# A change to a kernel

A Trainium2 kernel in raw Bass. Each change is traced through the code before it is run; then its result is given, and at the end why.

## The inputs

From the reference program:

~~~python
D_MODEL = 1024
BATCH = 1
SEQ = 512
DEPTH = 2
CTX_LEN = 256
GRID_W = 64
N_POOL_GROUPS = 4
POOL_GROUP = 128
POOL_WIDTH = N_POOL_GROUPS * POOL_GROUP
POOL_WINDOWS = (2, 4, 8, 16)
GLA_HEADS = 4
GLA_DK = 64
GLA_DV = 128
GLA_KW = GLA_HEADS * GLA_DK
GLA_VW = GLA_HEADS * GLA_DV
GATE_RANK = 16
GATE_TAU = 16.0
CHUNK = 64
D_FF = 2816
N_MOD = 9
EPS = 1e-6
OFF_K = 0
OFF_V = OFF_K + GLA_KW
OFF_AF = OFF_V + GLA_VW
OFF_AB = OFF_AF + GATE_RANK
OFF_Q = OFF_AB + GATE_RANK
OFF_R = OFF_Q + GLA_KW
OFF_POOL = OFF_R + GLA_VW
OFF_GP = OFF_POOL + POOL_WIDTH
OFF_GG = OFF_GP + D_MODEL
IN_COLS = OFF_GG + D_MODEL
kernel_name = "hybrid_pool_gla_macaron_dit"
_drawn_inputs = setup_inputs
def setup_inputs(seed: int = 0) -> dict:
    key = jax.random.key(seed)
    ks = jax.random.split(key, 24)
    f32 = jnp.float32
    L = DEPTH
    def nrm(k, shape, fan):
        return jax.random.normal(k, shape, f32) * (fan ** -0.5)
    def near_one(k, shape):
        return 1.0 + 0.02 * jax.random.normal(k, shape, f32)
    def small(k, shape, s):
        return s * jax.random.normal(k, shape, f32)
    return {
        "x": jax.random.normal(ks[0], (BATCH, SEQ, D_MODEL), f32),
        "c": jax.random.normal(ks[1], (BATCH, D_MODEL), f32),
        "ctx": jax.random.normal(ks[2], (BATCH, CTX_LEN, D_MODEL), f32),
        "c_ctx": jax.random.normal(ks[3], (D_MODEL,), f32),
        "w_mod": nrm(ks[4], (L, D_MODEL, N_MOD * D_MODEL), D_MODEL),
        "b_mod": small(ks[5], (L, N_MOD * D_MODEL), 0.02),
        "norm_w": near_one(ks[6], (L, 3, D_MODEL)),
        "ffn1_up": nrm(ks[7], (L, D_MODEL, 2 * D_FF), D_MODEL),
        "ffn1_down": nrm(ks[8], (L, D_FF, D_MODEL), D_FF),
        "w_in": nrm(ks[9], (L, D_MODEL, IN_COLS), D_MODEL),
        "w_af_up": nrm(ks[10], (L, GATE_RANK, GLA_KW), GATE_RANK),
        "b_af": small(ks[11], (L, GLA_KW), 0.1),
        "w_ab_up": nrm(ks[12], (L, GATE_RANK, GLA_KW), GATE_RANK),
        "b_ab": small(ks[13], (L, GLA_KW), 0.1),
        "gla_norm_w": near_one(ks[14], (L, GLA_DV)),
        "pool_w": nrm(ks[15], (L, N_POOL_GROUPS, POOL_GROUP, POOL_GROUP), POOL_GROUP),
        "pool_scale": near_one(ks[16], (L, POOL_WIDTH)),
        "w_br_pool": nrm(ks[17], (L, POOL_WIDTH, D_MODEL), POOL_WIDTH),
        "w_br_gla": nrm(ks[18], (L, GLA_VW, D_MODEL), GLA_VW),
        "w_out": nrm(ks[19], (L, D_MODEL, D_MODEL), D_MODEL),
        "ffn2_up": nrm(ks[20], (L, D_MODEL, 2 * D_FF), D_MODEL),
        "ffn2_down": nrm(ks[21], (L, D_FF, D_MODEL), D_FF),
        "final_norm_w": near_one(ks[22], (D_MODEL,)),
    }
def setup_inputs(seed=0):
    import zlib
    import numpy as np
    out = dict(_drawn_inputs(seed))
    spreads = {}
    factors = {'b_af': 3.124, 'b_ab': 3.597, 'gla_norm_w': 8.0, 'pool_scale': 6.014, 'final_norm_w': 2.82}
    for name, (base, spread) in spreads.items():
        noise = np.random.default_rng([zlib.crc32(name.encode()), seed]).standard_normal(out[name].shape)
        drawn = base * np.exp(spread * noise) if base else spread * noise
        out[name] = __import__('jax').numpy.asarray(drawn.astype(out[name].dtype))
    for name, factor in factors.items():
        out[name] = (out[name] * factor).astype(out[name].dtype)
    return out
~~~

## The kernel

This version passes the check below. Parts that the changes do not touch are left out, as marked.

~~~python
from contextlib import ExitStack
import numpy as np
import concourse.bass as bass
from concourse import mybir
P = 128
D = 1024
SEQ = 512
CTX = 256
NT = SEQ + CTX
DEPTH = 2
GRID_W = 64
GRID_H = SEQ // GRID_W
WINDOWS = (2, 4, 8, 16)
HEADS = 4
DK = 64
DV = 128
KW = HEADS * DK
# ... lines 18 to 37 left out
MODC = N_MOD * DC
# ... lines 39 to 45 left out
JOB_COLS = 2 * 2 * P // BLK
# ... lines 47 to 103 left out
    two = lambda what, off, i: [(what, off + (2 * i + s) * P, P, 2 * i + s) for s in range(2)]
    return [two("k", OFF_K, 0), [("a", OFF_AF, 2 * RANK, 0)], two("q", OFF_Q, 0), two("v", OFF_V, 0), two("v", OFF_V, 1)]
def fill_units():
    two = lambda what, off: [(what, off + i * P, P, i) for i in range(4)]
# ... lines 108 to 120 left out
def gla_slot(l, kind, pr=0, i=0):
# ... lines 122 to 140 left out
def build(nc, t):
    plan = make_plan()
    ctx = ExitStack()
    def sem(name):
        return ctx.enter_context(nc.semaphore(name))
    def sb(name, shape, dt=F32):
        return ctx.enter_context(nc.sbuf_tensor(name, shape, dt))
# ... lines 148 to 155 left out
    masks = sb("masks", [P, 2, 2 * P], U8)
# ... lines 157 to 162 left out
    class Layout:
        def __init__(self):
            self.stack, self.n = ExitStack(), 0
        def __call__(self, name, shape, dt=F32):
            return self.stack.enter_context(nc.sbuf_tensor(name, shape, dt))
# ... lines 168 to 214 left out
    qbd = lay("qbd", [P, 2, 2, NT])
# ... lines 216 to 220 left out
    kt = lay("kt", [P, 2, NT])
    att = lay("att", [P, 2, 2 * P])
# ... lines 223 to 249 left out
    ps = ctx.enter_context(nc.psum_tensor("ps", [P, 8 * 512], F32))
    def bank(b, c0=0, n=512):
        return ps[:, 512 * b + c0:512 * b + c0 + n]
    def pair_ps(b, s, part, rows=P):
        t0, n = part
        c = 512 * (3 * b + s) if t0 == 0 else 512 * (3 * b + 2) + CTX * s
        return ps[0:rows, c:c + n]
# ... lines 257 to 314 left out
    prep_ready = sem("prep_ready")
# ... lines 316 to 321 left out
    att_ready = sem("att_ready")
# ... lines 323 to 357 left out
    def at_least(eng, s, value):
        if not isinstance(value, int) or value > 0:
            eng.wait_ge(s, value)
# ... lines 361 to 363 left out
    def first_mod_ps(j):
        b = FIRST_BANKS[(j - VEC_JOBS) // 2]
        return ps[0:2, 512 * b + 2 * P * (j % 2):512 * b + 2 * P * (j % 2 + 1)]
    class Steps:
        def __init__(self, eng, s):
            self.eng, self.s, self.n = eng, s, 0
        def link(self, ins):
            self.n += 1
            ins.then_inc(self.s, 1)
            self.eng.wait_ge(self.s, self.n)
# ... lines 374 to 387 left out
    def following(ph):
        nxt = plan[plan.index(ph) + 1]
        return nxt, {"proj": 1}.get(nxt["kind"], 2 * nxt["ffn"])
    def norm_parts(nxt):
        before = plan[plan.index(nxt) - 1] if nxt is not plan[0] else nxt
# ... lines 393 to 412 left out
    def fill_ps(j, part):
        return bank((3, 5)[j % 2]) if part[0] == 0 else bank(7 if j == FILL - 1 else (4, 2)[j % 2], 0, CTX)
# ... lines 415 to 423 left out
    def jobs_pending(ph):
        before = plan[plan.index(ph) - 1] if ph is not plan[0] else ph
        return before if before["jobs"] and ph is not plan[0] else None
    def batches_before(ph):
        return sum(1 for p in plan[:plan.index(ph)] if p["jobs"])
# ... lines 429 to 445 left out
                    job, g = UNIT_JOBS[unit - u0]
                    if job == "z":
                        z_products(pe, l, p0, g)
                    else:
                        transpose_v(pe, l, p0, g)
                unit += 1
    def z_products(pe, l, p0, g):
        pr, d = g // 2, g % 2
        at_least(pe, misc_free, MISC * l + g)
        pe.wait_ge(pair_free, p0 + 2)
        pe.wait_ge(s_mix, 16 * 4 * (l + 1))
        for t0, c in BOTH:
            mm = nc.tensor.matmul(ps[:, 3072 + t0:3072 + t0 + c], wup[0:2 * RANK, d, pr * P:(pr + 1) * P],
                                  alow[0:2 * RANK, t0:t0 + c], start=True, stop=True)
        mm.then_inc(misc_ready, 1)
    def transpose_v(pe, l, p0, g):
        pe.wait_ge(misc_free, MISC * l + 4 + g)
        pe.wait_ge(pair_free, p0 + 4 + g // 2)
        for b in range(NBLK):
            mm = nc.tensor.transpose(bank(6, b * P, P), vf[:, g % 2, b * P:(b + 1) * P], ident[:])
        mm.then_inc(misc_ready, 1)
    def pool_ps(g):
        return 3 if g % 2 == 0 else 5
    def pool_products(pe, l, p0, g):
        if g == 0:
            pe.wait_ge(fill_free, (FILL - 1) * (l + 1))
        if g == 1:
            pe.wait_ge(pair_free, p0)
        pe.wait_ge(pooled, 4 * l + g + 1)
        pe.wait_ge(s_poolw, 16 * (l + 1))
        pe.wait_ge(misc_free, MISC * l + 8 + max(0, g - 1))
        for t0, c in parts_of("proj", l, "u"):
            mm = nc.tensor.matmul(ps[:, 512 * pool_ps(g) + t0:512 * pool_ps(g) + t0 + c], poolw[:, g, :],
                                  u[:, g, t0:t0 + c], start=True, stop=True)
        mm.then_inc(misc_ready, 1)
    def fill_tensor(pe, l, u0, p0, unit_products):
        gla = gla_tensor(pe, l, p0)
        due = next(gla)
        def between(slot):
            nonlocal due
            while due <= slot:
                due = next(gla, NEVER)
        for j, (what, _, _, _) in enumerate(fill_units()):
            unit = u0 + AHEAD + j
            if j < 2:
                pe.wait_ge(pair_free, p0 + 4 + j)
            else:
                pe.wait_ge(fill_free, (FILL - 1) * l + j - 1)
            outs = [(pt, fill_ps(j, pt)) for pt in parts_of("proj", l, what)]
            mm = unit_products(unit, unit % 2, DC, hhi, hlo, outs, None, lambda slot: between(SLOTS * j + slot))
            mm.then_inc(w_used, 1)
        between(NEVER - 1)
    def o_before(l, pr):
        return 2 * sum(blocks(i) for i in range(l)) + pr * blocks(l)
    def kend(pr):
        return bsum[:, 0:2, :] if pr else kend0
    def kend_bank(pr, i):
        return 1 if pr else (0, 1, 6, 7)[i]
    def gla_tensor(pe, l, p0):
        nb = blocks(l)
        def transpose_kend(pr, i):
            d, half = KEND_ORDER[i]
            pe.wait_ge(kend_ready, 4 * l + 2 * pr + d + 1)
            if pr:
                pe.wait_ge(kpad_ready, 8 * l + 4 * pr + i)
            for b in range(NBLK // 2):
                t0 = (3 * half + b) * P
                mm = nc.tensor.transpose(bank(kend_bank(pr, i), b * P, P), kend(pr)[:, d, t0:t0 + P], ident[:])
            mm.then_inc(kend_t, 1)
        def kv_products(pr, s):
            kv0 = (2 * l + pr) * KV_STEPS
            at_least(pe, kv_used, kv0 + s - 1)
            for d, order in enumerate((FWD, BWD)):
                c = order[s]
                for h in range(2):
                    r = slice(h * DK, (h + 1) * DK)
                    mm = nc.tensor.matmul(bank(s % 2, d * DV, DV)[r], kpad[:, d, c // 2, c % 2, r],
                                          vt[:, c // 2, (2 * pr + h) * DV:(2 * pr + h + 1) * DV], start=True, stop=True)
# ... lines 524 to 535 stand in the diff
            pe.wait_ge(att_ready, ob + b + 1)
            at_least(pe, o_used, ob + b)
            o = bank(0, 0, 2 * P)
            terms = [(o[:, h * P:(h + 1) * P], vt[:, b, (2 * pr + h) * DV:(2 * pr + h + 1) * DV],
                      att[:, b % 2, h * P:(h + 1) * P]) for h in range(2)]
            for half in range(2):
                c = 2 * b + half
                for d, order in enumerate((FWD, BWD)):
                    if c != order[0]:
                        terms.append((o.rearrange("p (h c) -> p h c", h=2)[:, :, half * CHUNK:(half + 1) * CHUNK],
                                      states[:, d, c, :],
                                      qbd[:, d, :, c * CHUNK:(c + 1) * CHUNK]))
            for n, (out, lhsT, rhs) in enumerate(terms):
                mm = nc.tensor.matmul(out, lhsT, rhs, start=(n == 0), stop=(n == len(terms) - 1),
                                      skip_group_check=True)
            mm.then_inc(o_ready, 1)
        def variances(h):
            pe.wait_ge(osq_ready, 4 * l + h + 1)
            for b in range(nb):
                mm = nc.tensor.matmul(bank(1, h * NBLK + b, 1), osq[:, h, b * P:(b + 1) * P], ones[:, 0:1],
                                      start=True, stop=True)
            if h == HEADS - 1:
                mm.then_inc(ovar_ready, 1)
        for i in range(4):
            yield gla_slot(l, "kend", 0, i)
            if i == 0:
                pe.wait_ge(pair_free, p0 + 5)
            if i == 2:
                pe.wait_ge(misc_free, MISC * l + 6)
            transpose_kend(0, i)
        for pr in range(2):
            for s in range(KV_STEPS):
                yield gla_slot(l, "kv", pr, s)
                if s == 0:
                    pe.wait_ge(kpad_ready, 8 * l + 4 * pr + 2)
                    pe.wait_ge(misc_free, MISC * l + 6 + 2 * pr)
                    pe.wait_ge(kpad_zero, l + 1)
                    at_least(pe, o_used, o_before(l, pr))
                if s == 2:
                    pe.wait_ge(kpad_ready, 8 * l + 4 * pr + 4)
# ... lines 576 to 585 stand in the diff
                    pe.wait_ge(kv_used, (2 * l + pr + 1) * KV_STEPS)
                outputs(pr, b)
                if b + 2 < nb:
                    yield gla_slot(l, "o", pr, b + 0.5)
                    scores(pr, b + 2)
                for i in range(4):
                    if pr == 0 and b <= 1 + i / 2 < b + 1:
                        yield gla_slot(l, "kend", 1, i)
                        transpose_kend(1, i)
                if pr == 1 and b in (2, 3):
                    yield gla_slot(l, "var", 1, b - 2)
                    variances(b - 2)
        for h in (2, 3):
            yield gla_slot(l, "var", 1, h)
            variances(h)
    def onorm_ps(h, buf):
        c = 3072 if h in (0, 3) else 1536 * (1 - buf) + NT * (h - 1)
        return ps[:, c:c + NT]
    def onorm_tensor(pe, l, buf, heads):
        pe.wait_ge(orec_ready, l + 1)
        for h in heads:
            if h == 3:
                pe.wait_ge(oy_ready, 4 * l + 1)
            for b in range(blocks(l)):
                mm = nc.tensor.transpose(onorm_ps(h, buf)[:, b * P:(b + 1) * P],
                                         tok[:, h * NBLK + b:h * NBLK + b + 1].to_broadcast([P, P]), ident[:])
            mm.then_inc(obc_ready, 1)
    def gates_steps(pe, l, p0, buf, unit, slot):
        if unit == 0 and slot in (1, 4, 7, 10):
            pool_products(pe, l, p0, (1, 4, 7, 10).index(slot))
        if unit == 1 and slot == 1:
            pe.wait_ge(misc_free, MISC * (l + 1))
            onorm_tensor(pe, l, buf, (0, 1, 2))
        if unit == 1 and slot == 9:
            onorm_tensor(pe, l, buf, (3,))
    def w_load_count(unit, slot4):
        return 4 * unit + (16 - 4 * slot4)
    def proj_scalar(act, steps, l, u0, p0, split_hi):
        unit = 0
        for n, units in enumerate(proj_pairs()):
            buf = (p0 + n) % 2
            for s, (what, _, _, _) in enumerate(units):
                if unit:
                    split_hi(u0 + unit + 1, (u0 + unit + 1) % 4, (u0 + unit + 1) % 2)
                if what in "ka" and s == len(units) - 1:
                    act.wait_ge(w_used, u0 + unit + 1)
                    act.wait_ge(pair_free, p0 + n)
                    for i, (_, _, m, idx) in enumerate(units):
                        for pt in parts_of("proj", l, what):
                            t0, c = pt
                            dst = alow[0:m, t0:t0 + c] if what == "a" else kq[:, idx, t0:t0 + c]
                            ins = nc.scalar.activation(dst, pair_ps(buf, i, pt, m), ACT.Copy)
                    ins.then_inc(pair_free, 1)
                job, g = UNIT_JOBS.get(unit, ("", 0))
                if job == "z":
                    row = (ROW_BAF, ROW_BAB)[g % 2] + g // 2
                    act.wait_ge(misc_ready, MISC * l + g + 1)
                    at_least(act, b_ready, 4 * l + g)
                    nc.scalar.activation(z[:, 0, :], ps[:, 3072:3072 + NT], ACT.Abs,
                                         bias=vecs[:, l, row:row + 1]).then_inc(z_abs, 1)
                    act.wait_ge(z_abs, 4 * l + g + 1)
                    if g == 0:
                        nc.scalar.preload_act_table_set("natural_log_exp_and_others")
                    steps.link(nc.scalar.activation(z[:, 0, :], z[:, 0, :], ACT.Exp, scale=-1.0))
                    nc.scalar.activation(z[:, 0, :], z[:, 0, :], ACT.Ln, bias=1.0).then_inc(z_log, 1)
                unit += 1
    def gla_scalar(act, steps, l, u0, p0, split_hi):
        nb = blocks(l)
        c = nb * P
        fill, done = fill_units(), 0
        def fill_to(slot):
            nonlocal done
            while done < FILL and SLOTS * (done + 1) + 1 <= slot:
                j = done
                unit = u0 + AHEAD + j + 2
                split_hi(unit, unit % 4, unit % 2)
                what, _, _, idx = fill[j]
# ... lines 663 to 678 left out
        def key_factors(pr):
            for d in range(2):
                nc.scalar.activation(kt[:, d, :], bsum[:, 2 * pr + d, :], ACT.Exp, scale=-1.0 / TAU).then_inc(ekt_ready, 1)
        def query_factors(pr):
            for d in range(2):
                for h in range(2):
                    r = slice(h * DK, (h + 1) * DK)
                    ins = nc.scalar.activation(qbd[r, d, h, 0:c], bsum[r, 2 * pr + d, 0:c], ACT.Exp, scale=1.0 / TAU)
                ins.then_inc(eq_ready, 1)
        def pad_kend(pr, i):
            d, half = KEND_ORDER[i]
            act.wait_ge(kend_t, 8 * l + 4 * pr + i + 1)
            src = bank(kend_bank(pr, i), 0, NT // 2).rearrange("p (b n) -> p b n", b=NBLK // 2)
            blk = slice(3 * half, 3 * half + 3)
# ... lines 693 to 708 left out
        for pr in range(2):
            ob = o_before(l, pr)
            for b in range(nb):
# ... lines 712 to 716 left out
                act.wait_ge(o_ready, ob + b + 1)
                nc.scalar.activation(kq[:, pr:pr + 3:2, b * P:(b + 1) * P],
                                     bank(0, 0, 2 * P).rearrange("p (h n) -> p h n", h=2), ACT.Copy).then_inc(o_used, 1)
# ... lines 720 to 722 left out
                if pr == 1 and b == 0:
                    act.wait_ge(o_used, ob)
# ... lines 725 to 734 left out
        src = bank(1, 0, HEADS * NBLK).rearrange("p (h b) -> p h b", h=HEADS)[:, :, 0:nb]
# ... lines 736 to 738 left out
    def gates_ahead_scalar(act, l, split_branch):
        c = blocks(l) * P
        for g in range(4):
            act.wait_ge(misc_ready, MISC * l + 9 + g)
            nc.scalar.activation(yphi[:, g * NT:g * NT + c], ps[:, 512 * pool_ps(g):512 * pool_ps(g) + c], ACT.Copy,
# ... lines 744 to 751 left out
    def proj_vector(dve, steps, l, u0, p0, split_lo):
        nc.vector.memset(wup[:], 0.0).then_inc(set_up, 1)
        unit = 0
        for n, units in enumerate(proj_pairs()):
            buf = (p0 + n) % 2
            for s, (what, _, _, idx) in enumerate(units):
# ... lines 758 to 762 left out
                if what in "qv" and s == len(units) - 1:
                    dve.wait_ge(w_used, u0 + unit + 1)
                    dve.wait_ge(pair_free, p0 + n)
                    if what == "v":
                        at_least(dve, misc_ready, MISC * l + 3 + idx)
                    for i, (_, _, m, k) in enumerate(units):
                        for pt in parts_of("proj", l, what):
                            t0, c = pt
                            dst = kq[:, 2 + k, t0:t0 + c] if what == "q" else vf[:, i, t0:t0 + c]
                            ins = nc.vector.tensor_scalar(dst, pair_ps(buf, i, pt), DK ** -0.5 if what == "q" else 1.0,
                                                          None, ALU.mult)
                    ins.then_inc(pair_free, 1)
                job, g = UNIT_JOBS.get(unit, ("", 0))
                if job == "z":
                    d = g % 2
                    row = (ROW_BAF, ROW_BAB)[d] + g // 2
                    dve.wait_ge(z_abs, 4 * l + g + 1)
                    nc.vector.tensor_scalar(z[:, 1, :], ps[:, 3072:3072 + NT], vecs[:, l, row:row + 1], 0.0,
                                            ALU.add, ALU.min).then_inc(misc_free, 1)
                    dve.wait_ge(z_log, 4 * l + g + 1)
                    dve.wait_ge(misc_free, MISC * l + g + 1)
                    steps.link(nc.vector.tensor_tensor(z[:, 1, :], z[:, 1, :], z[:, 0, :], ALU.subtract))
                    if g == 0:
                        dve.wait_ge(s_mix, 16 * 4 * (l + 1))
                    if d == 0:
                        nc.vector.tensor_tensor_scan(bsum[:, g, :], reset[:], z[:, 1, :], 0.0, ALU.mult,
                                                     ALU.add).then_inc(b_ready, 1)
                    else:
                        steps.link(nc.vector.tensor_tensor_scan(z[:, 2, :], reset[:], z[:, 1, :], 0.0, ALU.mult, ALU.add))
                        zc = z[:, 2, :].rearrange("p (n c) -> p n c", c=CHUNK)
                        steps.link(nc.vector.tensor_tensor(
                            z[:, 0, :].rearrange("p (n c) -> p n c", c=CHUNK),
                            zc[:, :, CHUNK - 1:CHUNK].to_broadcast([P, NCH, CHUNK]), zc, ALU.subtract))
                        nc.vector.tensor_tensor(bsum[:, g, :], z[:, 0, :], z[:, 1, :], ALU.add).then_inc(b_ready, 1)
                elif job == "vt":
                    if g == 0:
                        to_end(dve, l, 0)
                    else:
                        scale_kend(dve, l, 0)
                    copy_v(dve, l, g)
                unit += 1
    def copy_v(dve, l, g):
        dve.wait_ge(misc_ready, MISC * l + 5 + g)
        nc.vector.tensor_copy(vt[:, :, g * DV:(g + 1) * DV],
                              bank(6, 0, NT).rearrange("p (b n) -> p b n", b=NBLK)).then_inc(misc_free, 1)
    def to_end(dve, l, pr):
        dve.wait_ge(b_ready, 4 * l + 2 * pr + 2)
        if pr:
            dve.wait_ge(eq_ready, 4 * l + 2)
        for d in range(2):
            b = bsum[:, 2 * pr + d, :].rearrange("p (n c) -> p n c", c=CHUNK)
            e = (CHUNK - 1, 0)[d]
            nc.vector.tensor_tensor(kend(pr)[:, d, :].rearrange("p (n c) -> p n c", c=CHUNK),
                                    b[:, :, e:e + 1].to_broadcast([P, NCH, CHUNK]), b, ALU.subtract).then_inc(d_ready, 1)
    def scale_kend(dve, l, pr):
        for d in range(2):
            dve.wait_ge(eend_ready, 4 * l + 2 * pr + d + 1)
            nc.vector.tensor_tensor(kend(pr)[:, d, :], kq[:, pr, :], kend(pr)[:, d, :], ALU.mult).then_inc(kend_ready, 1)
    def scale_queries(dve, l, pr, d, h):
        c = blocks(l) * P
        dve.wait_ge(eq_ready, 4 * l + 2 * pr + d + 1)
        r = slice(h * DK, (h + 1) * DK)
        ins = nc.vector.tensor_tensor(qbd[r, d, h, 0:c], kq[r, 2 + pr, 0:c], qbd[r, d, h, 0:c], ALU.mult)
        if h:
            ins.then_inc(prep_ready, 1)
    def gla_vector(dve, steps, l, u0, split_lo):
        nb = blocks(l)
        done = 0
        def fill_to(slot):
            nonlocal done
            while done < FILL and SLOTS * (done + 1) + 1 <= slot:
                unit = u0 + AHEAD + done + 2
                split_lo(unit, unit % 4, unit % 2)
                done += 1
        def scale_keys(pr, d):
            dve.wait_ge(ekt_ready, 4 * l + 2 * pr + d + 1)
            nc.vector.tensor_tensor(kt[:, d, :], kq[:, pr, :], kt[:, d, :], ALU.mult)
        def mask_scores(pr, b):
# ... lines 841 to 849 stand in the diff
            if s:
                dve.wait_ge(kv_used, kv0 + s)
            for d, order in enumerate((FWD, BWD)):
                ch, nxt = order[s], order[s + 1]
                kv = bank(s % 2, d * DV, DV)
                if s == 0:
                    ins = nc.vector.tensor_copy(states[:, d, nxt, :], kv)
                else:
                    ins = nc.vector.scalar_tensor_tensor(
                        out=states[:, d, nxt, :], in0=states[:, d, ch, :], scalar=dec[:, d, ch:ch + 1],
                        in1=kv, op0=ALU.mult, op1=ALU.add)
            ins.then_inc(kv_used, 1)
        unit = u0 + AHEAD + 1
        split_lo(unit, unit % 4, unit % 2)
        scale_keys(0, 0)
        scale_queries(dve, l, 0, 1, 0)
        scale_queries(dve, l, 0, 1, 1)
        dve.wait_ge(dec_ready, 2 * l + 1)
        for s in range(KV_STEPS):
            fill_to(gla_slot(l, "kv", 0, s))
            state_step(0, s)
            if s == 1:
# ... lines 872 to 879 stand in the diff
            mask_scores(0, b)
            if b == 2:
                scale_kend(dve, l, 1)
        fill_to(gla_slot(l, "o", 0, nb - 1))
        dve.wait_ge(o_ready, o_before(l, 0) + nb)
        dve.wait_ge(dec_ready, 2 * l + 2)
        for s in range(KV_STEPS):
            fill_to(gla_slot(l, "kv", 1, s))
            state_step(1, s)
            if s in (1, 2):
                scale_keys(1, s - 1)
            if 3 <= s <= 6:
                scale_queries(dve, l, 1, (s - 3) // 2, (s - 3) % 2)
            if s == 8:
                mask_scores(1, 0)
        mask_scores(1, 1)
        for b in range(2, nb):
            fill_to(gla_slot(l, "o", 1, b - 1.5))
            mask_scores(1, b)
        fill_to(gla_slot(l, "var", 1, HEADS - 1))
        dve.wait_ge(ostd_ready, l + 1)
        v = tok[:].rearrange("p (h b) -> p h b", h=HEADS)[:, :, 0:nb]
        nc.vector.reciprocal(v, v).then_inc(orec_ready, 1)
        fill_to(NEVER)
    def gates_ahead_vector(dve, l, buf, split_branch):
        c = blocks(l) * P
        for g in range(4):
            dve.wait_ge(yp_hi, 4 * l + g + 1)
            nc.vector.scalar_tensor_tensor(
                out=yplo[:, g * NT:g * NT + c], in0=ps[:, 512 * pool_ps(g):512 * pool_ps(g) + c],
                scalar=vecs[:, l, ROW_PS + g:ROW_PS + g + 1], in1=yphi[:, g * NT:g * NT + c].bitcast(F32),
                op0=ALU.mult, op1=ALU.subtract).then_inc(misc_free, 1)
        split_branch()
        for h in range(HEADS):
            dve.wait_ge(obc_ready, 4 * l + (1, 3, 3, 4)[h])
            dve.wait_ge(oscaled, 4 * l + h + 1)
            nc.vector.scalar_tensor_tensor(
                out=kq[:, h // 2 + 2 * (h % 2), 0:c], in0=onorm_ps(h, buf)[:, 0:c], scalar=vecs[:, l, ROW_GN:ROW_GN + 1],
                in1=bsum[:, h, 0:c], op0=ALU.mult, op1=ALU.mult).then_inc(oy_ready, 1)
            if h:
                split_output(dve, l, h - 1, c)
        split_output(dve, l, HEADS - 1, c)
    def split_output(dve, l, h, c):
        dve.wait_ge(yghi_ready, 4 * l + h + 1)
        nc.vector.tensor_tensor(yglo[:, h * NT:h * NT + c], kq[:, h // 2 + 2 * (h % 2), 0:c],
                                yghi[:, h * NT:h * NT + c].bitcast(F32), ALU.subtract).then_inc(yg_ready, 1)
    with ctx:
        block = ctx.enter_context(nc.Block())
        @block.sync
        def _(sp):
            wm = [t["w_mod"][l].rearrange("(c p) n -> p c n", p=P) for l in range(DEPTH)]
            def load_mod(job, layer, buf, unit):
                at_least(sp, w_used, unit)
                if isinstance(job, int) and job < START_JOBS + 2:
                    sp.wait_ge(mod_done, START_JOBS)
                else:
                    sp.wait_ge(mod_step, DC * 2 * (job - START_JOBS - 1))
                sp.dma_start(modraw[:, buf], wm[layer][:, :, ds((job - layer * MODJ) * 2 * P, 2 * P)]
                             ).then_inc(mod_loaded[buf], 16)
            def load_unit(unit, slot, src, k, cols=P):
                at_least(sp, lo_split, unit - 3)
                sp.dma_start(wraw[:, slot, 0:k, 0:cols], src).then_inc(w_loaded[slot], 16)
            for l in range(DEPTH):
                for name, row in (("b_mod", ROW_BMOD), ("norm_w", ROW_NORM), ("b_af", ROW_BAF),
                                  ("b_ab", ROW_BAB), ("gla_norm_w", ROW_GN), ("pool_scale", ROW_PS)):
                    src = t[name][l]
                    src = src.rearrange("a (r q) -> (a r) q", q=P) if len(src.shape) == 2 else \
                        src.rearrange("(r q) -> r q", q=P)
                    sp.dma_start(vrow[row:row + src.shape[0], l, :], src).then_inc(s_rows, 16)
            sp.dma_start(vrow[ROW_X1:ROW_X1 + DC, 0, :], t["c"][0].rearrange("(r q) -> r q", q=P)).then_inc(s_rows, 16)
            sp.dma_start(vrow[ROW_X2:ROW_X2 + DC, 0, :], t["c_ctx"].rearrange("(r q) -> r q", q=P)).then_inc(s_rows, 16)
            sp.dma_start(vrow[ROW_X1:ROW_X1 + DC, 1, :], t["final_norm_w"].rearrange("(r q) -> r q", q=P)).then_inc(s_rows, 16)
            for j in FIRST_ORDER:
                sp.dma_start(first_mod_columns(j), wm[0][:, :, j * 2 * P:(j + 1) * 2 * P]).then_inc(first_loaded[j], 16)
            for ph in plan:
                l, kind, u0, j0 = ph["layer"], ph["kind"], ph["unit"], ph["job"]
                f0, fk = THIRDS[ph["third"]]
# ... lines 957 to 1012 left out
        def _(pe):
# ... lines 1014 to 1059 left out
            def norm_sum(parts, used, squares):
                blocks_in = [b for pt in parts for b in part_blocks(pt)]
                pe.wait_ge(sq_used, used)
                for j in range(SQ_ADDED - 1, DC):
                    if j >= SQ_ADDED:
                        pe.wait_ge(sq_ready, squares - DC + j + 1)
                    for b in blocks_in:
                        src = (ssq if j < SQ_ADDED else sq[:, j % 2])[:, b * P:(b + 1) * P]
                        mm = nc.tensor.matmul(bank(7, 256 + b, 1), src, ones[:, 0:1],
# ... lines 1069 to 1073 left out
            def norm_spread(n, parts, jobs):
                pe.wait_ge(mod_done, jobs)
                pe.wait_ge(rec_ready, n + 1)
                for pt in parts:
                    for b in part_blocks(pt):
                        mm = nc.tensor.transpose(bank(6, b * P, P), tok[:, b:b + 1].to_broadcast([P, P]), ident[:])
                mm.then_inc(bc_ready, 1)
            def mod_sums(ph):
                n0, n1 = jobs_of(ph)
                pe.wait_ge(mod_reduced, n1 - START_JOBS)
                at = plan.index(ph) % 2, n0 - ph["job"], n1 - ph["job"]
                for q in range(P // BLK):
                    mm = nc.tensor.matmul(bank(6, 0, 4 * (n1 - n0))[BLK * q:BLK * (q + 1)], fold[:],
                                          mred[:, at[0], at[1]:at[2], q:JOB_COLS:P // BLK], start=True, stop=True)
# ... lines 1088 to 1090 left out
            for l in range(DEPTH):
                mm = nc.tensor.transpose(bank(7, l * P, ROWS[l]), vrow[0:ROWS[l], l, :], ident[0:ROWS[l], 0:ROWS[l]])
# ... lines 1093 to 1095 left out
            for j in range(DC):
                at_least(pe, xt_used, j - 1)
                for b in range(NBLK):
                    mm = nc.tensor.transpose(bank(2 * (j % 2), b * P, P), xrow[:, b, j * P:(j + 1) * P], ident[:])
# ... lines 1100 to 1111 left out
            def transpose_first_mod(i):
                pe.wait_ge(first_row, i + 1)
                for b in range(4 * i, 4 * i + 4):
                    mm = nc.tensor.transpose(bank(5, 2 * b, 2), mod_row[0:2, b * P:(b + 1) * P], ident[0:2, 0:2])
                mm.then_inc(first_t, 1)
            def first_sums(i):
                pe.wait_ge(first_step, 2 * DC * (i + 1))
                for j in (2 * i, 2 * i + 1):
                    for c in range(2):
                        for h in range(2):
                            mm = nc.tensor.matmul(bank(5, P + 4 * j + 2 * c + h, 1), first_acc[:, j, c, h * P:(h + 1) * P],
# ... lines 1123 to 1129 left out
            for b in range(NBLK):
                mm = nc.tensor.transpose(bank(6, b * P, P), tok[:, b:b + 1].to_broadcast([P, P]), ident[:])
# ... lines 1132 to 1150 left out
            def products_ahead(ph, s, part, kk):
# ... lines 1152 to 1154 left out
                o = bank(3 * (p % 2) + s % 2, 0, n)
                first = part is ph["ahead"][0]
                if first:
                    at_least(pe, pair_free, p - 1)
# ... lines 1159 to 1180 left out
            for n_ph, ph in enumerate(plan):
# ... lines 1182 to 1190 left out
                for a, b, jobs in segments(ph):
                    def body(i, jobs=jobs):
                        for h in range(2):
                            pair, buf = p0 + 2 * i + h, (p0 + h) % 2
                            at_least(pe, pair_free, pair - 1)
# ... lines 1196 to 1236 left out
            for j in range(DC):
                pe.wait_ge(ht_ready, h_base(3 * DEPTH) + j + 1)
                at_least(pe, out_row, j - 1)
                for b in range(XBLK):
                    mm = nc.tensor.transpose(bank(j % 2, b * P, P), htmp[:, j % 2, b * P:(b + 1) * P], ident[:])
                mm.then_inc(out_t, 1)
        @block.scalar
        def _(act):
            steps = Steps(act, act_step)
            def split_hi(unit, slot4, slot2, used=None):
                act.wait_ge(w_loaded[slot4], w_load_count(unit, slot4))
                at_least(act, w_used, unit - 1 if used is None else used)
# ... lines 1249 to 1269 left out
            def tail(ph):
# ... lines 1271 to 1276 left out
                nxt = plan[plan.index(ph) + 1]
# ... lines 1278 to 1292 left out
            def squares(n, j, parts):
                at_least(act, sq_used, SQ_ADDED * n + j - 1)
# ... lines 1295 to 1297 left out
            def root(n, parts):
                act.wait_ge(var_ready, n + 1)
                b, nb = parts[0][0] // P, sum(pt[1] for pt in parts) // P
                nc.scalar.activation(tok[:, b:b + nb], bank(7, 256 + b, nb), ACT.Sqrt, bias=eps[:, 0:1],
# ... lines 1302 to 1325 left out
            for j in range(DC):
                act.wait_ge(xt_ready, j + 1)
                nc.scalar.activation(x[:, j * NT:(j + 1) * NT], bank(2 * (j % 2), 0, NT), ACT.Copy).then_inc(xt_used, 1)
# ... lines 1329 to 1336 left out
            for n_ph, ph in enumerate(plan):
# ... lines 1338 to 1340 left out
                if kind == "proj":
                    proj_scalar(act, steps, l, u0, p0, split_hi)
                    gla_scalar(act, steps, l, u0, p0, split_hi)
# ... lines 1344 to 1391 left out
            for j in range(DC):
                act.wait_ge(out_t, j + 1)
                nc.scalar.activation(orow[:, :, j * P:(j + 1) * P], bank(j % 2).rearrange("p (b n) -> p b n", b=XBLK),
                                     ACT.Copy).then_inc(out_row, 1)
        @block.vector
        def _(dve):
            steps = Steps(dve, dve_step)
# ... lines 1399 to 1402 left out
            def mod_accumulate(job, buf, ks):
                if ks[0] == 0:
                    dve.wait_ge(mod_loaded[buf], 8 * job + (16 - 8 * buf - 8 * START_JOBS))
                for k in ks:
                    for c in range(2):
# ... lines 1408 to 1410 left out
                        else:
                            dve.wait_ge(mod_step, 2 * DC * (job - START_JOBS) + 2 * k - 1 + c)
                            ins = nc.vector.scalar_tensor_tensor(
# ... lines 1414 to 1417 left out
            def mod_reduce(ph, job, buf, i, h):
# ... lines 1419 to 1421 left out
                at = JOB_COLS * (8 * (plan.index(ph) % 2) + h)
                nc.vector.tensor_reduce(mred[:].rearrange("p a j n -> p (a j n)")[:, ds(2 * JOB_COLS * i + at, JOB_COLS)],
                                        htmp[:, 0, 0:4 * P].rearrange("p (j n) -> p j n", n=BLK),
                                        mybir.AxisListType.X, ALU.add).then_inc(mod_reduced, 1)
            def mod_finish(ph):
# ... lines 1427 to 1429 left out
                sums = bank(6, 0, 4 * (n1 - n0)).rearrange("p (j c h) -> p j c h", c=2, h=2)
                row = ROW_BMOD + 2 * (n0 - layer * MODJ)
                for c in range(2):
                    at = c * DEPTH * MODC + 2 * n0
                    ins = nc.vector.tensor_tensor(
                        modv[:, at:at + 2 * (n1 - n0)].rearrange("p (j h) -> p j h", h=2), sums[:, :, c, :],
# ... lines 1436 to 1441 left out
            def first_accumulate(i):
# ... lines 1443 to 1445 left out
                for k in range(DC):
                    if i == 1 and k == DC // 2:
                        reciprocals(0, BOTH)
                    for c in range(2):
# ... lines 1450 to 1453 left out
                        else:
                            dve.wait_ge(first_step, 2 * DC * i + 2 * k - 1 + c)
                            ins = nc.vector.scalar_tensor_tensor(out=acc, in0=columns[:, :, k, :], scalar=scalar, in1=acc,
                                                                 op0=ALU.mult, op1=ALU.add)
                        ins.then_inc(first_step, 1)
            def first_modulation():
                first_accumulate(0)
                first_accumulate(1)
                for i in range(2):
                    dve.wait_ge(mod_sum, 4 * i + 4)
                    nc.vector.tensor_copy(mod_row[0:2, 4 * i * P:4 * (i + 1) * P],
                                          ps[0:2, 512 * FIRST_BANKS[i]:512 * (FIRST_BANKS[i] + 1)]
# ... lines 1466 to 1471 left out
                for e in range(2):
                    at = e * DEPTH * MODC
                    nc.vector.tensor_tensor(
                        modv[:, at:at + n].rearrange("p (j h) -> p j h", h=2),
                        bank(5, P, 2 * n).rearrange("p (j c h) -> p j c h", c=2, h=2)[:, :, e, :],
                        vecs[:, 0, ROW_BMOD:ROW_BMOD + n].rearrange("p (j h) -> p j h", h=2), ALU.add)
                    ins = nc.vector.tensor_tensor(
                        modv[:, at + n:at + 2 * START_JOBS],
                        bank(5, 0, 2 * n).rearrange("p (n c) -> p n c", c=2)[:, :, e],
                        vecs[:, 0, ROW_BMOD + n:ROW_BMOD + 2 * START_JOBS], ALU.add)
                ins.then_inc(mod_done, START_JOBS)
            def amplitudes(l, which):
                dve.wait_ge(mod_done, mod_needed(l, 3 * which + 2))
                for e in range(2):
                    sc = e * DEPTH * MODC + l * MODC + (3 * which + 1) * DC
                    steps.link(nc.vector.scalar_tensor_tensor(
# ... lines 1488 to 1514 left out
            def norm_chunk(ph, i):
                nxt, which = following(ph)
                norm_step(i, 3 * nxt["layer"] + which, nxt["layer"], which, norm_parts(nxt), h_row,
                          ps[:, 3072:3072 + NT])
# ... lines 1519 to 1524 left out
            def update_ahead(ph, s, half):
# ... lines 1526 to 1532 left out
                nc.vector.scalar_tensor_tensor(
                    out=x[:, n * NT + t0:n * NT + t0 + m], in0=bank(3 * (p % 2) + s % 2, 0, m),
# ... lines 1535 to 1569 left out
            steps.link(nc.vector.tensor_tensor(fold[:], ident[:, 0:BLK], ident[:, BLK:2 * BLK], ALU.add))
            for q in (2, 3):
                steps.link(nc.vector.tensor_tensor(fold[:], fold[:], ident[:, BLK * q:BLK * (q + 1)], ALU.add))
            dve.wait_ge(vec_t, 1)
            for l in range(DEPTH):
                ins = nc.vector.tensor_copy(vecs[:, l, 0:ROWS[l]], bank(7, l * P, ROWS[l]))
# ... lines 1576 to 1578 left out
            nc.vector.tensor_copy(masks[:].rearrange("p d n -> p (d n)"), mrow[:])
# ... lines 1580 to 1583 left out
            for i in range(2 * DC + 1):
                norm_step(i, 0, 0, 0, BOTH, h_row, ps[:, 3072:3072 + NT])
            for n_ph, ph in enumerate(plan):
# ... lines 1587 to 1589 left out
                if kind == "proj":
                    proj_vector(dve, steps, l, u0, p0, split_lo)
                    gla_vector(dve, steps, l, u0, split_lo)
                    continue
                def make_gates(kind=kind, l=l, ph=ph):
                    w = {"out": 5}.get(kind, 2 + 6 * ph["ffn"])
                    dve.wait_ge(mod_done, mod_needed(l, w + 1))
                    for e in range(2):
                        g0 = e * DEPTH * MODC + l * MODC + w * DC
                        steps.link(nc.vector.tensor_scalar(gate[:, e * DC:(e + 1) * DC], modv[:, g0:g0 + DC],
# ... lines 1600 to 1605 left out
                for a, b, jobs in segments(ph):
                    def body(i, jobs=jobs):
                        for h in range(2):
# ... lines 1609 to 1626 left out
                            if kind == "up":
                                dve.wait_ge(silu_done, s0 + 2 * i + h + 1)
                                at_least(dve, m_ready, m0 + 2 * i + h - 1)
                                for pt in parts:
                                    ins = nc.vector.tensor_tensor(mtmp[:, h, pt[0]:pt[0] + pt[1]], pair_ps(buf, 1, pt),
# ... lines 1632 to 1637 left out
                            elif kind in ("down", "out"):
                                dve.wait_ge(w_used, unit + 2)
                                for s in range(2):
                                    n = 4 * i + 2 * h + s
                                    for t0, m in parts:
                                        e = cond_of((t0, m))
                                        ins = nc.vector.scalar_tensor_tensor(
# ... lines 1645 to 1650 left out
                            else:
                                dve.wait_ge(w_used, unit + 2)
                                dve.wait_ge(pair_free, pair)
                                for s in range(2):
                                    for t0, m in parts:
                                        v = mf[:, s, ds(i * NT + t0, m)]
                                        ins = nc.vector.tensor_tensor(v, pair_ps(buf, s, (t0, m)), v, ALU.mult)
# ... lines 1658 to 1670 left out
            for j in range(DC):
                at_least(dve, out_t, j - 1)
                nc.vector.scalar_tensor_tensor(out=htmp[:, j % 2, 0:SEQ], in0=x[:, j * NT:j * NT + SEQ],
                                               scalar=vecs[:, 1, ROW_X1 + j:ROW_X1 + j + 1], in1=ps[:, 3072:3072 + SEQ],
                                               op0=ALU.mult, op1=ALU.mult).then_inc(ht_ready, 1)
        @block.gpsimd
        def _(pool):
            steps = Steps(pool, pool_step)
            def add_squares(j, parts, squares, used):
                t0, c = parts[0][0], sum(pt[1] for pt in parts)
                pool.wait_ge(sq_ready, squares)
                at_least(pool, sq_used, used - 1)
                nc.gpsimd.tensor_tensor(ssq[:, t0:t0 + c], ssq[:, t0:t0 + c], sq[:, j % 2, t0:t0 + c],
                                        ALU.add).then_inc(sq_used, 1)
            def odd_chunks(a, parts):
                for i in range(1, 2 * DC, 2):
                    e, j = divmod(i, DC)
                    t0, m = parts[e]
                    col = slice(j * NT + t0, j * NT + t0 + m)
# ... lines 1690 to 1693 left out
            def windows(n, w, rows):
# ... lines 1695 to 1697 left out
                while k < w:
                    m = n + w - 2 * k
                    steps.link(nc.gpsimd.tensor_tensor(view(1 - i, 0, m), view(i, 0, m), view(i, k, k + m), ALU.add))
                    i, k = 1 - i, 2 * k
                return view(i, 0, n), view(1 - i, 0, n)
            def pad_edges(n, w, rows):
                v = padded[0][:, 0:rows * (n + w)].rearrange("p (r c) -> p r c", c=n + w)
                steps.link(nc.gpsimd.memset(v[:, :, 0:w // 2], 0.0))
                steps.link(nc.gpsimd.memset(v[:, :, n + w // 2:n + w], 0.0))
                return v[:, :, w // 2:n + w // 2]
            def pool_groups(l, p0):
                pool.wait_ge(s_mix, 16 * 4 * (l + 1))
                pool.wait_ge(misc_ready, MISC * l + 8)
                for g, w in enumerate(WINDOWS):
                    pool.wait_ge(fill_free, (FILL - 1) * l + g + 1)
                    src = u[:, g, :]
                    if w // 2 >= GRID_H:
                        rows, n = 1, SEQ // 2
                        steps.link(nc.gpsimd.tensor_tensor(racc[:, 0:n], src[:, 0:n], src[:, n:2 * n], ALU.add))
                        while n > GRID_W:
                            n //= 2
                            steps.link(nc.gpsimd.tensor_tensor(racc[:, 0:n], racc[:, 0:n], racc[:, n:2 * n], ALU.add))
                    else:
                        rows = GRID_H
                        steps.link(nc.gpsimd.tensor_copy(racc[:, 0:GRID_W], src[:, 0:GRID_W]))
                        steps.link(nc.gpsimd.tensor_tensor(racc[:, GRID_W:], src[:, GRID_W:SEQ],
                                                           src[:, 0:SEQ - GRID_W], ALU.add))
                        for o in range(-(w // 2), w // 2):
                            if o not in (-1, 0):
                                a, b = max(0, -o) * GRID_W, (GRID_H - max(0, o)) * GRID_W
                                steps.link(nc.gpsimd.tensor_tensor(racc[:, a:b], racc[:, a:b],
                                                                   src[:, a + o * GRID_W:b + o * GRID_W], ALU.add))
                    inner = pad_edges(GRID_W, w, rows)
                    steps.link(nc.gpsimd.tensor_tensor(
# ... lines 1732 to 1734 left out
                    steps.link(nc.gpsimd.tensor_tensor(
# ... lines 1736 to 1739 left out
                    ins = nc.gpsimd.tensor_tensor(tokens, free, tokens, ALU.subtract)
                    if l < DEPTH - 1:
                        steps.link(ins)
                        inner = pad_edges(CTX, w, 1)
                        steps.link(nc.gpsimd.tensor_copy(inner, src[:, None, SEQ:NT]))
                        sums, free = windows(CTX, w, 1)
                        half = GRID_W // 2
                        for a, b, rec in ((0, half, recs[:, g, None, GRID_H:GRID_H + half]),
# ... lines 1748 to 1750 left out
                            steps.link(nc.gpsimd.tensor_tensor(free[:, :, a:b], sums[:, :, a:b], rec, ALU.mult))
                        ins = nc.gpsimd.tensor_tensor(src[:, None, SEQ:NT], free, src[:, None, SEQ:NT], ALU.subtract)
                    ins.then_inc(pooled, 1)
                    pool.wait_ge(pooled, 4 * l + g + 1)
            def clear_squares(n):
                at_least(pool, var_ready, n)
                steps.link(nc.gpsimd.memset(ssq[:], 0.0))
# ... lines 1758 to 1761 left out
            for ph in plan:
                l, kind, u0, p0 = ph["layer"], ph["kind"], ph["unit"], ph["pair"]
                if kind == "proj":
                    if l == 0:
                        steps.link(nc.gpsimd.memset(att[:], 0.0))
                    pool.wait_ge(misc_ready, MISC * l + 4)
                    pool.wait_ge(b_ready, 4 * (l + 1))
                    steps.link(nc.gpsimd.memset(qbd[DK:P, :, 0, :], 0.0))
                    nc.gpsimd.memset(qbd[0:DK, :, 1, :], 0.0).then_inc(qbd_zero, 1)
                    pool.wait_ge(qbd_zero, l + 1)
                    steps.link(nc.gpsimd.memset(kpad[CHUNK:P, :, :, 0, :], 0.0))
# ... lines 1773 to 1802 left out
    same = source // CHUNK == target // CHUNK
# ... lines 1804 to 1829 left out
~~~

## The check

Each version is built for the chip and then run in the instruction-level simulator with its race detector on. The run must end, and the outputs must be finite and agree with the reference within bounds. A version can fail by a data race, a semaphore race, a deadlock, NaN or inf, wrong values, a read of memory that it has not written, or a refusal by the build. The simulator fills memory that was never written with NaN and refuses most reads of bytes that still belong to an earlier tile.

## Change 1, to the kernel above

~~~diff
--- before.py
+++ after.py
@@ -524,12 +524,14 @@
             mm.then_inc(kv_ready, 1)
         def scores(pr, b):
             ob = o_before(l, pr)
-            at_least(pe, att_ready, ob + b - 1)
+            at_least(pe, att_ready, ob + b)
             if b == 0:
                 pe.wait_ge(prep_ready, 4 * l + 2 * pr + 2)
             for d in range(2):
-                mm = nc.tensor.matmul(bank(6 + b % 2, d * 2 * P, 2 * P), kt[:, d, b * P:(b + 1) * P],
-                                      qbd[:, d, :, b * P:(b + 1) * P], start=True, stop=True)
+                for h in range(2):
+                    r = slice(h * DK, (h + 1) * DK)
+                    mm = nc.tensor.matmul(bank(6 + h, d * P, P), kt[r, d, b * P:(b + 1) * P],
+                                          qbd[r, d, h, b * P:(b + 1) * P], start=True, stop=True)
             mm.then_inc(s_ready, 1)
         def outputs(pr, b):
             ob = o_before(l, pr)
@@ -576,10 +578,10 @@
                 kv_products(pr, s)
                 if pr == 0 and s in (2, 3):
                     transpose_v(pe, l, p0, s)
-                if s in ((4, 5), (7, 9))[pr]:
+                if s in ((4, 6), (7, 9))[pr]:
                     if pr == 0 and s == 4:
                         pe.wait_ge(misc_free, MISC * l + 8)
-                    scores(pr, ((4, 5), (7, 9))[pr].index(s))
+                    scores(pr, ((4, 6), (7, 9))[pr].index(s))
             for b in range(nb):
                 yield gla_slot(l, "o", pr, b)
                 if b == 0:
@@ -841,9 +843,14 @@
             ob = o_before(l, pr)
             dve.wait_ge(s_ready, ob + b + 1)
             at_least(dve, o_ready, ob + b - 1)
-            steps.link(nc.vector.copy_predicated(att[:, b % 2, :], masks[:, 0, :], bank(6 + b % 2, 0, 2 * P)))
-            nc.vector.copy_predicated(att[:, b % 2, :], masks[:, 1, :],
-                                      bank(6 + b % 2, 2 * P, 2 * P)).then_inc(att_ready, 1)
+            by_head = lambda v: v.rearrange("p (h n) -> p h n", h=2)
+            for d in range(2):
+                at = d * P
+                ins = nc.vector.copy_predicated(by_head(att[:, b % 2, :]), by_head(masks[:, d, :]),
+                                                by_head(ps[:, 3072:4096])[:, :, at:at + P])
+                if d == 0:
+                    steps.link(ins)
+            ins.then_inc(att_ready, 1)
         def state_step(pr, s):
             kv0 = (2 * l + pr) * KV_STEPS
             dve.wait_ge(kv_ready, kv0 + s + 1)
@@ -872,8 +879,8 @@
                 scale_keys(0, 1)
             if s in (2, 3):
                 copy_v(dve, l, s)
-            if s in (5, 6):
-                mask_scores(0, s - 5)
+            if s in (5, 7):
+                mask_scores(0, s // 2 - 2)
         to_end(dve, l, 1)
         for b in range(2, nb):
             fill_to(gla_slot(l, "o", 0, b - 1.5))
~~~

### Trace

1. Hunks in order.
 - `scores` wait: `att_ready` threshold goes from `ob + b - 1` to `ob + b`.
 - `scores` body: two K=128, N=256 matmuls into bank `6 + b % 2` become four K=64, N=128 matmuls, head h into bank `6 + h`, columns `d * P`; reads `kt[r]`, `qbd[r, d, h]`.
 - `gla_tensor`: for pair 0 the second `scores` call moves from s=5 to s=6.
 - `mask_scores`: two `copy_predicated` over 3-D views of `att`, `masks` and `ps[:, 3072:4096]`; touches `act`-side nothing, `att_ready` and the DVE step semaphore.
 - `gla_vector`: `mask_scores(0, 1)` moves from s=6 to s=7.

2. Arithmetic of the products. Formerly column `d*2P + h*P + n` held the sum over 128 partitions of `kt` and `qbd[:, d, h]`. The kernel clears `qbd[DK:P, :, 0, :]` and `qbd[0:DK, :, 1, :]`, so only rows `r` of head h contributed. The new product sums exactly those rows: h=0 rows 0-63, h=1 rows 64-127. The values stay the same. The zeros are still needed by `outputs`, and no wait on them is removed in the diff.

3. Legality of the operands. `lhsT` is [64, 128], `rhs` is [64, 128], and both start at partition 0 or both at 64. The Trainium skill (TensorE page) takes the row tile from the start partition of the operands, with 0/32/64/96 allowed; the output starts at partition 0, column tile 0. Each output is 128 fp32 columns inside one bank: bank 6 or 7, columns 0-127 or 128-255. This closes.

4. Do two row tiles meet in one bank? The issue order is (d0,h0) bank 6 row 0, (d0,h1) bank 7 row 64, (d1,h0) bank 6 row 0, (d1,h1) bank 7 row 64. Concurrent row tiles may not write one bank (the skill's PSUM page), but here head 0 alone writes bank 6 and head 1 alone bank 7. The `by head` bank choice closes it. `mm.then_inc(s_ready, 1)` sits on the last matmul; matmuls complete in program order by the TensorE page, so it covers all four.

5. PSUM bits. `start=True` of (d1,h0) clears the bits of bank 6, not the data of d0; no later matmul accumulates on the d0 columns. The d0 data stays readable. Closes.

6. Does the mask read the same cells? `by_head(ps[:, 3072:4096])` has shape [128, 2, 512]; sliced at `d * P` it gives [128, 2, 128] at banks 6 and 7, columns 0-127 for d=0 and 128-255 for d=1. That matches `bank(6 + h, d * P, P)`. `att[:, b % 2, :]` and `masks[:, d, :]` are 256 wide, viewed as [128, 2, 128] with head h at h*128, as before and as `outputs` reads (`att[:, b % 2, h * P:(h + 1) * P]`). Shapes agree. One operand is in PSUM; the mask and the output are in SBUF with start partition 0. `copy_v` already reads across banks 6 and 7 in one VectorE instruction. `d == 0` is linked, so the second copy on the same `att` waits for the first; the second carries `att_ready`. One `link` and one `att_ready` per block, as formerly.

7. Reuse of banks 6 and 7 between blocks. The banks no longer alternate: `scores(b)` overwrites what `mask_scores(b-1)` reads. The new wait is `att_ready >= ob + b`. Layer 0, pair 0, ob=0: b=0 no wait, b=1 waits 1, b=5 waits 5. The count b is reached by the d=1 copy of block b-1, which follows its linked d=0 copy. Pair 1: b=0 waits for every mask of pair 0. So no PE write overlaps a DVE read of these banks.

8. First-use ordering: `scores(0,0)` at s=4 now also writes bank 7. The latest earlier users are `transpose_v` (768 columns from bank 6, so bank 7 columns 0-255) and `transpose_kend(0,3)` in bank 7. The PE waits `misc_free, MISC*l + 8` at s=4, after four z and four `copy_v` increments. At s=2 it waited `kpad_ready, 8l + 4`, which stands after the four pads of pair 0 by its use of `4 * pr + i`. Both readers of bank 7 are done. The increments of `kpad_ready` are in left-out lines, but bank 7 was already rewritten by `transpose_v` at s=2 on that wait.

9. Does the last fill unit collide? `fill_ps` puts the context part of j = FILL-1 in bank 7. The slot table is left out. The last score block is nb-1 = 5, odd, which used bank 7 before too; every newly added bank 7 use (even blocks) is earlier on the PE queue than that one, and its mask earlier on DVE. For layer 1, `SEQ // P` gives 4 blocks, last block 3, again odd. So the last bank 7 score use keeps its place, and no new overlap with that unit arises. Bank 6 gains odd blocks; its next printed users after `gla_tensor` are the `onorm_ps` products, behind `orec_ready`, after all masks on DVE. `pr=1` kend transposes, kv products, outputs and variances use banks 0 and 1.

10. Deadlock, pair 0 kv loop. PE s=4: `scores(0,0)`. PE s=5: kv only. PE s=6: `kv_products(0,6)` first (waits kv_used 5), then `scores(0,1)` waits `att_ready` 1. DVE at s=5 does `state_step(0,5)`, whose kv was issued, then `mask_scores(0, 5//2-2 = 0)`, whose `s_ready` 1 came at s=4. It is met. DVE s=7: `state_step(0,7)` needs PE s=7, which follows `scores(0,1)`; then `mask_scores(0, 7//2-2 = 1)` waits `s_ready` 2 and `o_ready` 0. PE s=9 needs kv_used 8, given by `state_step(0,7)` before that mask. Had the calls stayed at s=5, the PE would have waited on the mask after `state_step(0,5)`, whose kv it had just issued; the move is for slack.

11. Pair 1 kv loop. `scores(1,0)` at s=7 waits ob (6): DVE finished pair 0's masks before its pair 1 loop. `scores(1,1)` at s=9 waits ob+1: `mask_scores(1,0)` follows `state_step(1,8)`, fed by PE s=8. Met.

12. Output loop. b=0: `outputs(0)` waits ob+1; `scores(2)` waits ob+2, mask 1, which needs only `s_ready` ob+2 and `o_ready` ob. b=1: `scores(3)` waits mask 2, which needs `s_ready` ob+3 and `o_ready` ob+1, both issued. Its `fill_to(gla_slot(.., 0.5))` slot is already passed. b=2: `scores(4)` waits mask 3, which on DVE stands after `scale_kend(dve, l, 1)`, waiting `eend_ready`. Could that depend on PE work behind `scores(4)`? `transpose_kend(1, 0)` and `(1, 1)` at b=1 already need `kend_ready` of at least one direction. The remaining direction needs only an ACT exponential of `kend`; the ACT lines are left out, but printed ACT waits between are `o_ready` up to `outputs(2)`, already issued. No cycle appears. b=3: `scores(5)` waits mask 4, fed by `scores(4)` and `outputs(2)`. Met.

13. Data readiness. `prep_ready` still gates b=0; `scale_keys(0, 1)` on DVE at s=1 precedes `state_step(0, 2)`, the last state step that the kv wait at s=4 observes. Later `scores` are only delayed, so no reader of `kt` or `qbd` moves ahead of its writer. Overwrites of `kt` and `qbd` for pair 1 hang on `s_ready`/`o_ready` totals, whose count per block is unchanged.

14. Weighing. The riskiest new access is the block b score write to both banks while block b-1 is being masked; `at_least(pe, att_ready, ob + b)` closes it. Row tiles are separated by bank, and the tightened wait closes no cycle in the printed lines. Residual doubt lies in the left-out ACT order around `eend_ready` and the builder's view of half-height fp32 tiles. The forecast is a pass.

Verdict before the run: it passes the check (chance of passing: 87 in 100).

### Result

The version passed the check. It also gave the right result on a Trainium2 chip.

## Why change 1 passed

A near version failed with a data race:

~~~text
PsumBankConflict: PSUM bank conflict (core 0): PE WRITE(ps) and the earlier PE WRITE(ps) both use PSUM bank 6, partitions 0-31, and nothing orders them: the earlier instruction is PE instruction #3903 and engine PE is only synchronized with PE instructions through #3890. PSUM collision: two Tensor Engine matmuls from different row tiles (stationary operands at SBUF partitions 0 and 64, tiling mode 64x128) write the same PSUM bank quadrant (partitions 0-127 and 0-127) without ordering. The PE array runs different row tiles of one tiling mode concurrently; on trn2 this is NRT error 1004 (PSUM_COLLISION) at 4 or more fp32 columns per matmul and silently wrong sums at 1-2 columns.
[cut]
~~~

From that version to this one (the hunks that bear on the fault; 2 others are left out):

~~~diff
--- before.py
+++ after.py
@@ -525,5 +525,5 @@
         def scores(pr, b):
             ob = o_before(l, pr)
-            at_least(pe, att_ready, ob + b - 1)
+            at_least(pe, att_ready, ob + b)
             if b == 0:
                 pe.wait_ge(prep_ready, 4 * l + 2 * pr + 2)
@@ -531,5 +531,5 @@
                 for h in range(2):
                     r = slice(h * DK, (h + 1) * DK)
-                    mm = nc.tensor.matmul(bank(6 + b % 2, (2 * d + h) * P, P), kt[r, d, b * P:(b + 1) * P],
+                    mm = nc.tensor.matmul(bank(6 + h, d * P, P), kt[r, d, b * P:(b + 1) * P],
                                           qbd[r, d, h, b * P:(b + 1) * P], start=True, stop=True)
             mm.then_inc(s_ready, 1)
@@ -844,7 +844,12 @@
             dve.wait_ge(s_ready, ob + b + 1)
             at_least(dve, o_ready, ob + b - 1)
-            steps.link(nc.vector.copy_predicated(att[:, b % 2, :], masks[:, 0, :], bank(6 + b % 2, 0, 2 * P)))
-            nc.vector.copy_predicated(att[:, b % 2, :], masks[:, 1, :],
-                                      bank(6 + b % 2, 2 * P, 2 * P)).then_inc(att_ready, 1)
+            by_head = lambda v: v.rearrange("p (h n) -> p h n", h=2)
+            for d in range(2):
+                at = d * P
+                ins = nc.vector.copy_predicated(by_head(att[:, b % 2, :]), by_head(masks[:, d, :]),
+                                                by_head(ps[:, 3072:4096])[:, :, at:at + P])
+                if d == 0:
+                    steps.link(ins)
+            ins.then_inc(att_ready, 1)
         def state_step(pr, s):
             kv0 = (2 * l + pr) * KV_STEPS
~~~

The change most easily breaks where two 64-row matmuls for different heads run in the PE array at once and write the same PSUM bank. What keeps it right is `bank(6 + h, d * P, P)`: head 0, with operands from partition 0, writes only bank 6; head 1, from partition 64, writes only bank 7.

The near version wrote `bank(6 + b % 2, (2 * d + h) * P, P)`, so both heads of one block met in one bank. Its message names two PE writes to bank 6 with stationary operands at partitions 0 and 64, and says PE was synchronized only through #3890. The rule is in the PSUM page of the Trainium skill and in the message: different row tiles may not write one bank concurrently. Disjoint columns do not help.

Moving the heads ends the alternation of banks between blocks. `at_least(pe, att_ready, ob + b)` therefore holds each block until the preceding mask has read both banks, and the new view of `ps[:, 3072:4096]` reads each head from its own bank. The original kernel's products used all 128 partitions, so it had no separate row tiles here.

The trace in hindsight. Step 4 decided it, with step 7 for reuse between blocks. Step 9 is false in "its next printed users after `gla_tensor` are the `onorm_ps` products". `pool_products` comes first: for odd g it starts at bank 5, and in layer 0 its 768 columns reach bank 6, columns 0 to 255, the span that `gates_ahead_scalar` reads. What protects the masks there is the last `outputs`, where PE waits `att_ready, ob + b + 1` before going on. Step 9 also rested on left-out slots, and step 12 on left-out ACT lines. The pass settles, for the runs made, the doubts about `eend_ready` and half-height fp32 tiles.

To carry over. When a full-height matmul is split into row tiles by start partition, check that different row tiles of one tiling mode never write the same PSUM bank quadrant unordered, even in disjoint columns. If the banks are reassigned to achieve that, recheck the wait that guards each bank's reuse.
